# A change to a kernel

A Trainium2 kernel in raw Bass. Each change is traced through the code before it is run; then its result is given, and at the end why.

## The inputs

From the reference program:

~~~python
D_MODEL = 1024
BATCH = 1
SEQ = 256
DEPTH = 1
ATT_HEADS = 8
ATT_KV_HEADS = 2
ATT_HEAD_DIM = 64
ATT_GROUP = ATT_HEADS // ATT_KV_HEADS
WINDOW = 128
BLOCK = 128
ML_HEADS = 4
ML_HEAD_DIM = 128
ML_CHUNK = 64
CONV_WIDTH = 4
MEM_LEN = 256
X_HEADS = 4
X_HEAD_DIM = 128
N_GROUPS = 4
EXPERTS_PER_GROUP = 8
N_EXPERTS = N_GROUPS * EXPERTS_PER_GROUP
TOP_K = 2
D_EXPERT = 512
MOE_BLOCK = 128
EPS = 1e-6
ATT_Q = ATT_HEADS * ATT_HEAD_DIM
ATT_KV = ATT_KV_HEADS * ATT_HEAD_DIM
ML_W = ML_HEADS * ML_HEAD_DIM
MIX_WIDTH = ATT_Q + ML_W
IN_SPLITS = [ATT_Q, ATT_KV, ATT_KV, 2 * ML_W, ML_W, ML_W, 2 * ML_HEADS]
IN_COLS = sum(IN_SPLITS)
IN_OFFSETS = [int(v) for v in np.cumsum(IN_SPLITS)[:-1]]
DEPTH_2 = 2
N_MIXERS = 4
D_FF = 2816
REL_BUCKETS = 32
REL_MAX_DIST = 2048
REL_HEADS = 8
A_HEADS = 8
A_HEAD_DIM = D_MODEL // A_HEADS
IDX_HEADS = 8
IDX_DIM = 64
TOPK_MAX = 256
Q_BLOCK = 128
A_IN = 3 * D_MODEL + IDX_HEADS * IDX_DIM + IDX_DIM + IDX_HEADS
B_CHUNK = 128
B_GROUPS = 8
def setup_inputs(seed=0):
    out = dict(first_inputs(seed))
    for name, value in second_inputs(seed + 1).items():
        if name != "x":
            out[name + "_2"] = value
    return out
def setup_inputs(seed=0):
    import zlib
    import numpy as np
    out = dict(_drawn_inputs(seed))
    spreads = {}
    factors = {'norm_cross': 8.0,
     'norm_mem': 4.162,
     'b_router_group': 16.131,
     'b_router_expert': 4.452,
     'b_b_in_2': 4.06,
     'b_ln_g_2': 3.416,
     'b_ln_b_2': 8.0,
     'norm_ffn': 3.106,
     'b_b_sp_2': 3.334}
    for name, (base, spread) in spreads.items():
        noise = np.random.default_rng([zlib.crc32(name.encode()), seed]).standard_normal(out[name].shape)
        drawn = base * np.exp(spread * noise) if base else spread * noise
        out[name] = __import__('jax').numpy.asarray(drawn.astype(out[name].dtype))
    for name, factor in factors.items():
        out[name] = (out[name] * factor).astype(out[name].dtype)
    return out
~~~

## The kernel

This version passes the check below. Parts that the changes do not touch are left out, as marked.

~~~python
import itertools
import numpy as np
import concourse.bass as bass
from concourse import mybir
from contextlib import ExitStack
F32 = mybir.dt.float32
F32R = mybir.dt.float32r
I32 = mybir.dt.int32
ALU = mybir.AluOpType
ACT = mybir.ActivationFunctionType
AX = mybir.AxisListType
NEG = -1.0e30
# ... lines 13 to 17 left out
CONST_AT = {"ident": (0, 128), "upper": (128, 512), "eye": (640, 512), "causal": (1152, 512),
            "iota": (1664, 32), "ones": (1696, 128), "alibi": (1828, 2048), "places": (3876, 256),
            "before": (4132, 32), "slot": (4164, 8), "ranks": (4172, 128), "odd": (4300, 32)}
CONST_W = 4332
KEPT_W = 1828
# ... lines 23 to 29 stand in the diff
def shape_constants():
    p = np.arange(128)[:, None]
    s = np.arange(256)[None, :]
    c = np.zeros((128, CONST_W), np.float32)
    def put(name, a):
        o, n = CONST_AT[name]
        c[:, o:o + n] = a.reshape(128, n)
    put("ident", np.eye(128))
# ... lines 38 to 43 left out
    put("iota", np.broadcast_to(np.arange(32), (128, 32)))
    put("places", np.broadcast_to(np.arange(256), (128, 256)))
    put("before", np.broadcast_to(np.arange(32) - 64, (128, 32)))
    put("slot", np.concatenate([128 * np.arange(4), 128 * (np.arange(4) % 2)])[None, :] + p + 1)
    put("ones", np.ones((128, 128)))
    put("ranks", np.broadcast_to(np.concatenate([np.arange(64) + 1, np.arange(64) + 513]), (128, 128)))
    put("odd", np.broadcast_to(4 * (np.arange(32) % 2), (128, 32)))
# ... lines 51 to 57 left out
class Signal:
    def __init__(self, sem, known, step=1):
        self.sem, self.known, self.step, self.n, self.now = sem, known, step, 0, {}
    def up(self, name):
        assert name not in self.now, name
        self.n += self.step
        self.now[name] = self.n
        return self.sem, self.step
    def at(self, name):
        assert not self.known or name in self.known, name
        return self.sem, self.known.get(name, self.step)
# ... lines 69 to 72 left out
def weight_parts():
# ... lines 74 to 83 left out
    def ffn(name, i, j):
# ... lines 85 to 116 left out
    rows, columns = ((0, 0), (512, 0)), ((0, 0), (0, 512))
# ... lines 118 to 143 left out
    ffn("f3", 1, 1)
# ... lines 145 to 153 left out
    buffer, left, after, extra = {}, {}, {}, {}
# ... lines 155 to 161 left out
        after[j] = None
# ... lines 163 to 166 left out
OPEN = ("w4", "pa", "w0", "w1", "pe", "w2", "wh0", "wl0", "pf", "pb", "pc", "w3", "pd", "pg", "wh1", "wl1", "wh2", "wl2",
# ... lines 168 to 171 left out
def expert_places(first, n):
    at, oldest = {}, list(OPEN)
    for x in range(n):
        some = OPEN if x < n - 40 else STEADY if x < n - 6 else LAST
        at[first + x] = next(p for p in oldest if p in some)
        oldest.remove(at[first + x])
# ... lines 178 to 184 stand in the diff
class Kernel:
    def __init__(self, nc, ctx, a, out, counts):
        self.nc, self.a, self.out = nc, a, out
        self.base = -(-nc.sbuf_base // 32) * 32
# ... lines 189 to 192 left out
        self.first, self.memory, self.cross, self.moe, self.f0, self.A, self.f1, self.f2, self.B, self.f3, self.end = [
            Stage(make, n) for n in STAGES]
        self.rest = Stage(make, "rest")
        self.w_hi, self.w_lo, self.w_used = make("w_hi"), make("w_lo"), make("w_used")
        self.d = {n: make("d_" + n, 16) for n in LANDINGS}
        self.parts, self.at = weight_parts()
        first, f0 = self.at["moe"], self.at["f0"]
        place, ring = expert_places(first, f0 - first)
        place.update({i: f"w{i % RING}" for i in range(first)})
        place.update({i: ring[(i - f0) % RING] for i in range(f0, len(self.parts))})
        self.lands = place
# ... lines 204 to 207 left out
        self.expert = range(first, f0)
        self.part_at = [0] + list(itertools.accumulate(128 * nk * w for nk, w, _ in self.parts))
        split = [i for i in range(len(self.parts)) if i not in self.expert]
        self.buffer, self.left, self.after, self.extra = split_plan(split, self.at["a_out"])
        for x in range(SPLIT):
            self.left[f0 + x] = max(i for i in self.expert if place[i][0:2] in ("wh", "wl") and int(place[i][2]) == self.buffer[f0 + x])
        at = self.place
        self.cst = at("cst", 0, KEPT_W)
        self.gcol = at("gcol", 1832, 128)
        self.rows = at("rows", 1960, 128)
        self.X = at("X", 2088, 2, 1024)
        self.xtmp = at("xtmp", 4136, 2, 512)
        self.small = at("small", 5160, 512)
        self.ring = at("ring", 5672, RING, PART)
        self.XT = (at("XTh", 15912, 8, 256, dtype=F32R), at("XTl", 17960, 8, 256, dtype=F32R))
        self.wh = at("wh", 20008, SPLIT, PART, dtype=F32R)
        self.wl = at("wl", 26152, SPLIT, PART, dtype=F32R)
        self.PS = ctx.enter_context(nc.psum_tensor("PS", [128, 4096], F32))
        self.xn_d = nc.dram_tensor("xn_d", (256, 1024), F32, kind="Internal").ap()
        self.y_d = nc.dram_tensor("y_d", (512, 1024), F32, kind="Internal").ap()
        self.toep = nc.dram_tensor("toep", (8, 128, 512), F32, kind="Internal").ap()
        self.ident, self.iota, self.ones = [self.const(n) for n in ("ident", "iota", "ones")]
        late = self.cst[:, CONST_AT["eye"][0]:CONST_AT["eye"][0] + LATE_W]
        self.late, self.places, self.before, self.slot = late, late[:, 0:256], late[:, 256:288], late[:, 288:296]
        self.ranks, self.odd = late[:, 296:424], late[:, 424:456]
# ... lines 233 to 235 left out
        self.tiny_at = 0
# ... lines 237 to 239 left out
        self.mx, self.dn, self.esk, self.lf, self.gi, self.ga = [tiny(16) for _ in range(6)]
# ... lines 241 to 248 left out
        here = self.here
        self.MT = (here("MTh", 0, 8, 256, dtype=F32R), here("MTl", 2048, 8, 256, dtype=F32R))
        self.mem, self.memg = here("mem", 4096, 2, 1024), here("memg", 6144, 2, 1024)
        self.xs1, self.gmix = here("xs1", 8192, 2, 1024), here("gmix", 10240, 1024)
        self.gmem = here("gmem", 18464, 1024)
# ... lines 254 to 263 left out
        self.crow, self.sel = here("crow", 13344, 256)[0:4, :], here("sel", 13600, 512)[0:4, :]
# ... lines 265 to 277 left out
        self.PT = [here(f"PT{x}", 256 * x, 256, dtype=F32R) for x in T]
# ... lines 279 to 282 left out
        self.y = (here("yh", 2048, 1024, dtype=F32R), here("yl", 3072, 1024, dtype=F32R))
        self.gfin = here("gfin", 13344, 1024)
        self.Z, self.none = at("Z", 4648, 4, 32), at("none", 4912, 64)
        self.rt, self.both = at("rt", 4776, 2, 36), at("both", 4848, 2, 32, dtype=F32R)
        self.lists2 = at("ints2", 4976, 64, dtype=I32)
        self.six2, self.gix2 = self.lists2[:, 0:32], self.lists2[:, 32:64]
        self.wr, self.wrg_flat = here("wr", 6176, 8, 36), here("wrg", 6464, 384)
        self.wrg = self.wrg_flat[:, 0:288].rearrange("p (k n) -> p k n", n=36)
        self.xgT = (here("xgT0", 6144, 8, 128), here("xgT1", 7168, 8, 128))
        self.Rk, self.H = at("Rk", 4136, 4, 128, dtype=F32R), at("H", 4648, 2, 128)
        self.rest_Rk, self.H0 = here("rest_Rk", 7168, 4, 128, dtype=F32R), here("H0", 7680, 2, 128)
        self.odp, self.odg = here("odp", 7936, 4, 16, dtype=F32R), here("odg", 8000, 4, 32)
        self.o12p = here("o12p", 20512, 4, 16)
        self.wk = here("wk", 20512, 4, 2, 32)
        self.ints, self.tok = here("ints", 20776, 72, dtype=I32), here("tok", 20848, 16)
        self.gseat = here("gseat", 20864, 32)
        self.rseat, self.most = self.gseat[:, 16:32], self.ints[:, 64:65]
        self.upper_r = at("upper_r", 4136, 2, 256, dtype=F32R)
        self.xcol = at("xcol", 15912, 8, 256)
        self.yr = here("yr", 2048, 2, 1024)
        self.rest_x, self.gs = at("rest_x", 17960, 1024), at("gs", 18984, 512)
        self.od = at("od", 19496, 2, 4, 32, dtype=F32R)
        self.yy = [here(f"yy{x}", 1024 * x, 1024) for x in range(4)]
        self.parks = {"pa": here("pa", 12320, PART), "pb": here("pb", 14368, PART), "pc": here("pc", 16416, PART),
                      "pd": here("pd", 18464, PART), "pe": here("pe", 8224, PART), "pf": here("pf", 10272, PART),
# ... lines 308 to 313 left out
        self.hT = (here("hTh", 2048, 22, 256, dtype=F32R), here("hTl", 7680, 22, 256, dtype=F32R))
        self.xg_ = here("xg_", 18864, 2, 1024)
        self.gain = self.xtmp.rearrange("p a b -> p (a b)")
        self.qA, self.kA = here("qA", 0, 8, 256), here("kA", 2048, 8, 256)
        self.pa = (here("probs0", 0, 1024), here("probs1", 1024, 2048))
        self.vA = here("vA", 4096, 2, 1024)
        self.qi, self.ki, self.ki2 = here("qi", 6144, 4, 256), here("ki", 7168, 256), here("ki2", 7424, 256)
# ... lines 321 to 325 left out
        self.ident_r = here("ident_r", 14976, 128, dtype=F32R)
        self.mk = (here("mk0", 15104, 128, dtype=F32R), here("mk1", 15232, 256, dtype=F32R))
        self.more_a = (here("more_ah", 6144, PART, dtype=F32R), here("more_al", 8192, PART, dtype=F32R))
        self.uT, self.vv = here("uT", 0, 24, 256), here("vv", 6144, 6, 2, 512)
        self.yT = (here("yTh", 6144, 24, 256, dtype=F32R), here("yTl", 0, 24, 256, dtype=F32R))
# ... lines 331 to 336 left out
    def place(self, name, o, *dims, dtype=F32):
        n = int(np.prod(dims))
        assert self.base + 4 * (o + n) <= self.nc.sbuf_usable_end, name
        return self.nc.alloc_sbuf_tensor_at(name, [128, *dims], dtype, offset=self.base + 4 * o).ap()
    def here(self, name, o, *dims, dtype=F32):
        return self.place(name, A0 + o, *dims, dtype=dtype)
    def const(self, name):
        o, n = CONST_AT[name]
        return self.cst[:, o:o + n]
    def tiny(self, n):
        o, self.tiny_at = self.tiny_at, self.tiny_at + n
        assert self.tiny_at <= 512
        return self.small[:, o:o + n]
    def bank(self, b, n=512, o=0):
        return self.PS[:, b * 512 + o:b * 512 + o + n]
    def col(self, name, k=0, n=1):
        o = GAIN[name] + k
        return self.gcol[:, o:o + n]
    def raw(self, i):
        n, p = self.parts[i][0] * self.parts[i][1], self.lands[i]
        return (self.parks[p] if p in self.parks else self.ring[:, int(p[1]), :])[:, 0:n]
    def landing(self, i):
        return self.d[self.lands[i]]
# ... lines 360 to 367 left out
def wide(x, n, m):
    return x.unsqueeze(2).broadcast_to([128, n, m])
def opened(k, place):
    m, c = k.first, k.cross
    if place == "pa":
# ... lines 373 to 388 left out
def load_part(sp, k, i):
# ... lines 390 to 392 left out
    if j is not None:
        sp.wait_ge(*(k.w_used if j in k.expert else k.w_lo).at(j))
    elif i in k.expert:
        for ready in opened(k, k.lands[i]):
            sp.wait_ge(*ready)
    sp.dma_start(k.raw(i), k.part_in(i)).then_inc(*k.landing(i).up(i))
def split_hi(s, k, i):
# ... lines 400 to 404 left out
    s.activation(k.pieces(i)[0], k.raw(i), ACT.Copy).then_inc(*k.w_hi.up(i))
# ... lines 406 to 412 left out
def split_half_hi(s, k, i, x):
    s.wait_ge(*(k.landing(i).at(i) if x else k.d[f"half{i}"].at(i)))
    s.activation(k.pieces(i)[0][:, HALVES[x]], k.raw(i)[:, HALVES[x]], ACT.Copy).then_inc(
# ... lines 416 to 430 left out
def add_rows(v, k, m, name, t, nn, b, scale=None):
# ... lines 432 to 438 left out
def enter_half(pe, k, m, t, nn, h, xg=None):
# ... lines 440 to 443 left out
        mm = pe.transpose(k.bank(entry_bank(h, t, nn), 128, 128 * j), src[:, t, o:o + 128], k.ident)
    mm.then_inc(*m.pe.up(f"xt{t}.{nn}"))
def enter_tensor(pe, k, m, t, h, xg=None):
    for nn in T:
        enter_half(pe, k, m, t, nn, h, xg)
def enter_gain(v, k, m, t, nn, ready, landed=None, gain=None, xg=None, x=None):
    if (t, nn) == (0, 0):
        v.wait_ge(*(k.d["gain"].at(m.name) if landed is None else landed))
    v.wait_ge(*ready)
    o = 512 * nn
    v.tensor_tensor((k.xg_ if xg is None else xg)[:, t, o:o + 512], (k.X if x is None else x)[:, t, o:o + 512],
                    (k.gain if gain is None else gain)[:, o:o + 512], ALU.mult).then_inc(*m.v.up(f"xg{t}.{nn}"))
def enter_high(s, k, m, t, h, xt=None, halves=T):
    for nn in halves:
        s.wait_ge(*m.pe.at(f"xt{t}.{nn}"))
        s.activation((k.XT if xt is None else xt)[0][:, 4 * nn:4 * nn + 4, 128 * t:128 * t + 128],
                     k.bank(entry_bank(h, t, nn)).rearrange("p (k i) -> p k i", k=4), ACT.Copy).then_inc(
            *m.s.up(f"xh{t}.{nn}"))
def enter_scalar(s, k, m, t, h, ready, xg=None):
# ... lines 463 to 468 left out
        mm = pe.transpose(k.bank(2 * t + nn, 128, 128 * j), k.X[:, t, o:o + 128], k.ident)
    mm.then_inc(*k.moe.pe.up(f"xt{t}.{nn}"))
def plain_copy(s, k, t, nn):
    s.wait_ge(*k.moe.pe.at(f"xt{t}.{nn}"))
    s.activation(k.xcol[:, 4 * nn:4 * nn + 4, 128 * t:128 * t + 128],
                 k.bank(2 * t + nn).rearrange("p (k i) -> p k i", k=4), ACT.Copy).then_inc(*k.moe.s.up(f"xc{t}.{nn}"))
# ... lines 475 to 477 left out
def enter_squares(s, k, m, t, ready, xg=None):
    s.wait_ge(*ready)
# ... lines 480 to 482 left out
    for nn in halves:
# ... lines 484 to 500 left out
def load_gain(g, k, m, row, used):
    g.wait_ge(*used)
    g.dma_start(k.gain, row.rearrange("(a n) -> a n", a=1).broadcast_to([128, 1024])).then_inc(
        *k.d["gain"].up(m.name))
def first_rows(pe, k, m, i, h):
    def rows(t, k0, k1):
# ... lines 507 to 518 left out
    for p in T:
        pe.wait_ge(*m.v.at(f"xl1.{p}"))
        rows(1, 4 * p, 4 * p + 4).then_inc(*k.w_used.up(i + p))
# ... lines 522 to 541 left out
        for nn in T:
# ... lines 543 to 608 left out
        pe.matmul(k.bank(b, 128), lhsT=left, rhs=right, start=True, stop=True)
def first_tensor(pe, k):
    m, PS, bank, XT, MT, M = k.first, k.PS, k.bank, k.XT, k.MT, k.memory
    pe.wait_ge(*m.v.at("warm"))
    warm(pe, k, k.warm, k.warm, 7, 10)
    pe.wait_ge(*k.d["ident"].at("ident"))
# ... lines 615 to 630 left out
    pe.wait_ge(*k.w_lo.at(1))
    opening(0, 6, 8)
    for p in T:
        pe.wait_ge(*m.v.at(f"xl1.{p}"))
# ... lines 635 to 641 stand in the diff
    pe.wait_ge(*m.v.at("diag1"))
    for t in T:
        mm = pe.matmul(bank(3, 128, 128 * t), lhsT=k.ones, rhs=k.diag[:, t, :], start=True, stop=True)
    mm.then_inc(*m.pe.up("rb"))
    pe.wait_ge(*m.v.at("gc"))
# ... lines 647 to 656 left out
    for t in T:
        pe.transpose(bank(3, 128, 128 * t), k.vT[:, 128 * t:128 * t + 128], k.ident)
    for t in T:
        mm = pe.transpose(bank(3, 8, 256 + 8 * t), k.gT[0:8, 128 * t:128 * t + 128], k.ident[0:8, 0:8])
# ... lines 661 to 669 left out
    def turn(t, b, n0):
        for n in range(n0, n0 + 8):
            h, j = (n, 0) if t == 0 else (n // 2, n % 2)
            mm = pe.transpose(PS[:, 512 * b + 128 * (n - n0):512 * b + 128 * (n - n0 + 1)],
                              k.L[t][:, h, 128 * j:128 * j + 128], k.ident)
# ... lines 675 to 694 left out
        mm = pe.matmul(bank(7, 128, 128 * t), lhsT=k.ones, rhs=k.diagm[:, t, :], start=True, stop=True)
# ... lines 696 to 712 left out
    pe.wait_ge(*k.d["cst"].at("cst"))
    for j in T:
        pe.matmul(PS[0:4, 3584:3840], lhsT=gi3[:, j, 0:4], rhs=k.eye[:, j, :], start=j == 0, stop=False)
        mm = pe.matmul(PS[0:4, 3584:3840], lhsT=nlf[:, j, :], rhs=k.upper[:, j, :], start=False, stop=j == 1)
    mm.then_inc(*m.pe.up("crow"))
    rows = [(2, 0, 0, 512), (3, 1, 0, 512)]
# ... lines 719 to 722 left out
    pe.wait_ge(*k.d["sel"].at("sel"))
    for h in range(4):
        mm = pe.matmul(PS[:, 2048 + 256 * h:2304 + 256 * h], lhsT=k.sel[:, 128 * h:128 * h + 128], rhs=k.crow,
                       start=True, stop=True)
# ... lines 727 to 739 left out
        mm = pe.matmul(PS[:, 256 * h:256 * h + 256], lhsT=k.cv[:, h, 128:256], rhs=k.cv[:, 4 + h, :], start=True,
                       stop=True)
# ... lines 742 to 865 left out
        for nn in T:
# ... lines 867 to 879 left out
    for nn in T:
        plain_half(pe, k, 0, nn)
    last(1, 1)
def first_vector(v, k):
    m, PS, bank, XT, M, c = k.first, k.PS, k.bank, k.XT, k.memory, k.cross
# ... lines 885 to 887 left out
    def scaled(t):
        for nn in T:
            enter_gain(v, k, m, t, nn, k.d[f"x{t}"].at(t), k.d["gmix"].at("gmix"), k.gmix, k.xs1)
# ... lines 891 to 901 left out
        enter_mean(v, k, m, t)
    for t in T:
        v.wait_ge(*m.g.at(f"rs{t}"))
        v.tensor_scalar(k.diag[:, t, :], k.ident, k.rstd[:, t:t + 1], None, ALU.mult).then_inc(*m.v.up(f"diag{t}"))
# ... lines 906 to 912 stand in the diff
    for t in T:
        for nn in T:
            enter_gain(v, k, M, t, nn, k.d["mem"].at("mem"), k.d["gmem"].at("gmem"), k.gmem, k.memg, k.mem)
    enter_low(v, k, M, 0, MEM_BANKS, k.MT)
# ... lines 917 to 931 left out
    ga3 = k.ga[:, 0:8].rearrange("p (t g) -> p t g", t=2)
    v.wait_ge(*k.d["b"].at("alibi"))
    v.tensor_tensor(gi3, bank(3, 16, 256).rearrange("p (t g) -> p t g", t=2),
                    k.bgate.unsqueeze(1).broadcast_to([128, 2, 8]), ALU.add).then_inc(*m.v.up("gi"))
    v.wait_ge(*m.v.at("gi"))
    v.scalar_tensor_tensor(ga3, fpre, -1.0, fpre, ALU.mult, ALU.max).then_inc(*m.v.up("ga"))
    v.tensor_scalar(lf3, fpre, 0.0, None, ALU.min).then_inc(*m.v.up("lf0"))
    for t in T:
        v.wait_ge(*M.g.at(f"rs{t}"))
        v.tensor_scalar(k.diagm[:, t, :], k.ident, k.rstdm[:, t:t + 1], None, ALU.mult).then_inc(*m.v.up(f"diagm{t}"))
# ... lines 942 to 976 left out
        v.tensor_scalar(k.cv[:, b, :], k.qkT[:, b, 1:257], k.col("convw", b), k.col("convb", b), ALU.mult,
                        ALU.add).then_inc(*m.v.up(f"cv{b}.0"))
        for j in range(1, 4):
            v.wait_ge(*m.v.at(f"cv{b}.{j - 1}"))
            v.scalar_tensor_tensor(k.cv[:, b, :], k.qkT[:, b, 1 + j:257 + j], k.col("convw", 8 * j + b), k.cv[:, b, :],
                                   ALU.mult, ALU.add).then_inc(*m.v.up(f"cv{b}.{j}"))
# ... lines 983 to 1032 left out
    v.wait_ge(*k.d["ga"].at("ga"))
# ... lines 1034 to 1068 left out
    v.wait_ge(*k.d["gl"].at("gl"))
# ... lines 1070 to 1144 left out
    v.wait_ge(*k.d["wr"].at("wre"))
    v.memset(k.wrg_flat[:, 288:384], 0.0)
    v.tensor_tensor(k.wrg, k.wr, wide(k.col("ffn", 0, 8), 8, 36), ALU.mult).then_inc(*k.moe.v.up("wrg"))
# ... lines 1148 to 1151 left out
        for nn in T:
# ... lines 1153 to 1155 left out
def first_scalar(s, k):
    m, PS, bank, a, XT, M, c = k.first, k.PS, k.bank, k.a, k.XT, k.memory, k.cross
    s.dma_start(k.gmix, a["norm_mix"].broadcast_to([128, 1024])).then_inc(*k.d["gmix"].up("gmix"))
    s.dma_start(k.rows[0:8, :], a["conv_b"][0].rearrange("(k p) -> k p", p=128)).then_inc(*k.d["rows"].up("convb"))
    s.dma_start(k.rows[8:40, :], a["conv_w"][0].rearrange("w (k p) -> (w k) p", p=128)).then_inc(
# ... lines 1161 to 1174 left out
    s.activation(k.frow, PS[0:8, 3072:3584], ACT.Copy).then_inc(*m.s.up("frow"))
    split_hi(s, k, k.after[i + 1])
    for t in T:
        s.wait_ge(*m.g.at(f"rs{t}"))
        s.wait_ge(*k.w_used.at(i + 1))
        s.activation(k.vm[:, t, :], bank(4 + t), ACT.Copy, scale=k.rstd[:, t:t + 1]).then_inc(*m.s.up(f"vm{t}"))
# ... lines 1181 to 1183 left out
    for t in T:
        s.activation(k.memg[:, t, :], k.mem[:, t, :], ACT.Square, accum_out=k.ssm[:, t:t + 1]).then_inc(
# ... lines 1186 to 1188 left out
    s.wait_ge(*m.v.at("ga"))
# ... lines 1190 to 1203 left out
    def turned(t, b, n0):
        s.wait_ge(*m.pe.at(f"pt{t}.{n0}"))
        s.activation(k.pT[:, n0:n0 + 8, :].rearrange("p a b -> p (a b)"), PS[:, 512 * b:512 * b + 1024],
                     ACT.Copy).then_inc(*m.s.up(f"pT{t}.{n0}"))
# ... lines 1208 to 1217 left out
    s.activation(k.crow, PS[0:4, 3584:3840], ACT.Copy).then_inc(*m.s.up("crow"))
# ... lines 1219 to 1238 left out
    for n in range(3):
        s.wait_ge(*m.pe.at(f"st{n}"))
        s.activation(k.pT[:, 4 * n:4 * n + 4, :].rearrange("p a b -> p (a b)"), bank(TURNED[n]), ACT.Copy).then_inc(
            *m.s.up(f"sT{n}"))
    s.wait_ge(*M.g.at("rs1"))
    for t in T:
        s.activation(k.vc[:, t, :], bank(2 + t), ACT.Copy, scale=k.rstdm[:, t:t + 1]).then_inc(*m.s.up(f"vc{t}"))
    split_hi(s, k, k.after[i + 13])
    split_hi(s, k, k.after[i + 14])
    for t in T:
        s.wait_ge(*m.pe.at(f"at{t}"))
        s.activation(XT[0][:, 0:4, 128 * t:128 * t + 128], bank(2 + t).rearrange("p (k i) -> p k i", k=4),
                     ACT.Copy).then_inc(*m.s.up(f"ah{t}"))
# ... lines 1252 to 1260 left out
    for t in T:
        s.wait_ge(*m.pe.at(f"ht{t}"))
        s.activation(XT[0][:, 4:8, 128 * t:128 * t + 128], bank(2 + t).rearrange("p (k i) -> p k i", k=4),
                     ACT.Copy).then_inc(*m.s.up(f"hh{t}"))
    i = k.at["out"]
    split_hi(s, k, k.after[i + 1])
    enter_scalar(s, k, c, 0, CROSS_BANKS, c.v.at("x0.1"), k.xsc)
    split_hi(s, k, k.after[i + 2])
    split_hi(s, k, k.after[i + 3])
    enter_scalar(s, k, c, 1, CROSS_BANKS, c.v.at("x1.1"), k.xsc)
    i = k.at["cq"]
    def row(t):
        s.wait_ge(*(k.w_used.at(i + 1) if t else c.pe.at("q0")))
        s.activation(k.qrow[:, t, :], bank(t), ACT.Copy).then_inc(*c.s.up(f"q{t}"))
    row(0)
    split_hi(s, k, k.after[i])
    s.wait_ge(*k.d["toep"].at("toep"))
    s.activation(k.upper_r, k.upper, ACT.Copy).then_inc(*k.moe.s.up("upper"))
# ... lines 1279 to 1287 left out
    def high(t):
        s.wait_ge(*c.pe.at(f"o{t}"))
        s.activation(XT[0][:, 0:4, 128 * t:128 * t + 128], bank(t).rearrange("p (h s) -> p h s", h=4),
                     ACT.Copy).then_inc(*c.s.up(f"oh{t}"))
    high(0)
    s.wait_ge(*c.pe.at("pt1"))
    s.activation(k.pcT[:, 1].rearrange("p a b -> p (a b)"), PS[:, 3072:4096], ACT.Copy).then_inc(*c.s.up("pT1"))
    high(1)
    moe_squares(s, k, 0)
    for nn in T:
        plain_copy(s, k, 0, nn)
def first_gpsimd(g, k):
    m, a, M, c = k.first, k.a, k.memory, k.cross
# ... lines 1301 to 1307 stand in the diff
                           ("bre", k.brout[:, 4:36], a["b_router_expert"].broadcast_to([128, 32]))):
        g.dma_start(dst, src).then_inc(*k.d["b"].up(name))
    enter_gpsimd(g, k, m)
    g.wait_ge(*m.pe.at("gc"))
    g.dma_start(k.alibi_flat, a["cst"][:, KEPT_W:KEPT_W + 2048]).then_inc(*k.d["b"].up("alibi"))
    g.dma_start(k.attg, a["norm_att_out"].broadcast_to([128, 512])).then_inc(*k.d["ga"].up("ga"))
    g.wait_ge(*m.s.at("frow"))
    g.dma_start(k.toep, k.frow.unsqueeze(1).broadcast_to([8, 128, 512])).then_inc(*k.d["toep"].up("toep"))
    g.dma_start(k.mlg, a["norm_ml_out"].broadcast_to([128, 512])).then_inc(*k.d["gl"].up("gl"))
    enter_gpsimd(g, k, M, k.rstdm)
    g.wait_ge(*m.pe.at("sc1"))
    g.dma_start(k.sel, a["hot"][32:36]).then_inc(*k.d["sel"].up("sel"))
    g.wait_ge(*m.pe.at("pt1.8"))
    g.dma_start(k.gcross, a["norm_cross"].broadcast_to([128, 1024])).then_inc(*k.d["gc"].up("gc"))
    g.wait_ge(*m.pe.at("crow"))
    g.dma_start(k.late, a["cst"][:, LATE_AT:LATE_AT + LATE_W]).then_inc(*k.d["late"].up("late"))
# ... lines 1324 to 1326 left out
    g.dma_start(k.wr[:, :, 0:4], a["w_router_group"][0].rearrange("(k p) n -> p k n", p=128)).then_inc(
        *k.d["wr"].up("wrg"))
    g.dma_start(k.wr[:, :, 4:36], a["w_router_expert"][0].rearrange("(k p) n -> p k n", p=128)).then_inc(
        *k.d["wr"].up("wre"))
# ... lines 1331 to 1335 left out
def first_sync(sp, k):
    a = k.a
    sp.dma_start(k.X[:, 0, :], a["x"][0, 0:128, :]).then_inc(*k.d["x0"].up(0))
    sp.dma_start(k.cst[:, 0:128], a["cst"][:, 0:128]).then_inc(*k.d["ident"].up("ident"))
# ... lines 1340 to 1343 left out
    sp.dma_start(k.X[:, 1, :], a["x"][0, 128:256, :]).then_inc(*k.d["x1"].up(1))
    load_part(sp, k, 2)
    ones = CONST_AT["iota"][0]
    sp.dma_start(k.cst[:, ones:KEPT_W], a["cst"][:, ones:KEPT_W]).then_inc(*k.d["ones"].up("ones"))
    load_part(sp, k, 3)
    sp.dma_start(k.gmem, a["norm_mem"].broadcast_to([128, 1024])).then_inc(*k.d["gmem"].up("gmem"))
    sp.dma_start(k.mem, a["mem"][0].rearrange("(t p) n -> p t n", p=128)).then_inc(*k.d["mem"].up("mem"))
    load_part(sp, k, 4)
    sp.dma_start(k.cst[:, 128:ones], a["cst"][:, 128:ones]).then_inc(*k.d["cst"].up("cst"))
    for i in range(5, k.at["moe"]):
        load_part(sp, k, i)
def moe_tensor(pe, k):
    m, bank = k.moe, k.bank
# ... lines 1357 to 1369 left out
    pe.wait_ge(*k.d["late"].at("late"))
# ... lines 1371 to 1373 left out
    for t, nn in ((1, 0), (1, 1), (0, 1), (0, 0)):
# ... lines 1375 to 1382 left out
        mm = pe.matmul(bank(0, 32, 32 * t), lhsT=k.upper_r[:, j, 128 * t:128 * t + 128], rhs=k.both[:, j, :],
                       start=False, stop=(t, j) == (1, 1))
    mm.then_inc(*m.pe.up("ranks"))
    for j in range(2):
        mm = pe.matmul(bank(1, 32), lhsT=k.upper_r[:, 0, 128:256], rhs=k.both[:, j, :], start=j == 0, stop=j == 1)
# ... lines 1388 to 1406 left out
        mm = pe.matmul(k.bank(2, 16), lhsT=k.Rk[:, q, :], rhs=k.odp[:, q, :], start=q == 0, stop=q == 3)
# ... lines 1408 to 1411 left out
        mm = pe.matmul(k.bank(3, 32), lhsT=k.Rk[:, q, :].bitcast(F32), rhs=k.odg[:, q, :], start=q == 0, stop=q == 3)
# ... lines 1413 to 1417 left out
        mm = pe.matmul(out, lhsT=k.rest_Rk[:, q, :], rhs=od[:, q], start=q == 0, stop=q == 3)
    mm.then_inc(*m.pe.up(p + "slots"))
def experts_tensor(pe, k):
    m, bank = k.moe, k.bank
    def turn_h(j):
        pe.wait_ge(*m.v.at(f"pr{j}"))
        for x in range(4):
            mm = pe.transpose(bank(1, 128, 128 * x), k.hr_[:, 128 * x:128 * x + 128], k.ident)
        mm.then_inc(*m.pe.up(f"ht{j}"))
    def wide_part(kind, j, p, b):
# ... lines 1428 to 1430 left out
        for n in range(4):
            kk = 4 * p + n
            for x in T:
                i, o = k.at[kind, 2 * j + x][p], slice(64 * x, 64 * x + 64)
# ... lines 1435 to 1438 left out
    def down(j, nn):
# ... lines 1440 to 1442 left out
        for n in range(4):
            for x in T:
                i, o = k.at["down", 2 * j + x][nn], slice(64 * x, 64 * x + 64)
# ... lines 1446 to 1449 left out
    def combine(j, nn):
        for x, ready in ((0, m.s.at(f"yh{j}.{nn}")), (1, m.v.at(f"yl{j}.{nn}"))):
            pe.wait_ge(*ready)
            for t in T:
                mm = pe.matmul(bank(4 + 2 * t + nn), lhsT=k.PT[j % 2][:, 128 * t:128 * t + 128],
                               rhs=k.y[x][:, 512 * nn:512 * nn + 512], start=False, stop=(j, x) == (15, 1))
                if (j, x) == (15, 1):
# ... lines 1457 to 1462 stand in the diff
            pe.wait_ge(*m.s.at(f"si{j - 1}"))
        wide_part("gate", j, 0, 0)
        if j:
            turn_h(j - 1)
# ... lines 1467 to 1476 left out
            pe.wait_ge(*m.v.at(f"PT{j - 1}"))
            for nn in T:
                combine(j - 1, nn)
        if j < 15:
# ... lines 1481 to 1489 stand in the diff
    warm(pe, k, k.ones, k.upper[:, 0, 0:128], 1, 4)
    combine(15, 0)
    down(15, 1)
    enter_half(pe, k, f, 0, 0, 0)
    enter_half(pe, k, f, 1, 0, 0)
    warm(pe, k, k.ones, k.upper[:, 0, 0:128], 1, 3)
    combine(15, 1)
    i = k.at["f0"]
    def rows(t, k0, k1):
# ... lines 1499 to 1502 left out
    pe.wait_ge(*m.s.at("x0.0"))
    pe.wait_ge(*k.w_lo.at("f0"))
    rows(0, 0, 2)
    pe.wait_ge(*k.w_lo.at(i))
    rows(0, 2, 4)
    enter_half(pe, k, f, 0, 1, 0)
    pe.wait_ge(*f.v.at("xl1.0"))
    pe.wait_ge(*m.s.at("x0.1"))
    rows(1, 0, 4).then_inc(*k.w_used.up(i))
# ... lines 1512 to 1514 left out
    rows(0, 4, 8)
    pe.wait_ge(*f.v.at("xl1.1"))
    rows(1, 4, 8).then_inc(*k.w_used.up(i + 1))
def moe_vector(v, k):
    m, bank = k.moe, k.bank
    st, wk = k.st, k.wk
    v.wait_ge(*k.d["late"].at("late"))
# ... lines 1522 to 1527 left out
    gl = k.rt[:, :, 0:4]
    oh, ex = wk[:, 0, :, 0:4], k.gx
    el, o1, o2 = wk[:, 1, :, :], wk[:, 2, :, :], wk[:, 3, :, :]
    def first_hit(p, ready, vals, n, hit, best, mark=ALU.is_equal):
        io, before = [x[:, 0:n].unsqueeze(1).broadcast_to([128, 2, n]) for x in (k.iota, k.before)]
        v.wait_ge(*m.v.at(ready))
# ... lines 1534 to 1543 left out
    v.tensor_tensor(ex, gl, wide(g1, 2, 4), ALU.subtract).then_inc(*m.v.up("gx"))
# ... lines 1545 to 1561 left out
    v.tensor_tensor(Z0.rearrange("p (q t) x -> p q t x", q=2), o12[:, :, :, 0:2],
                    cum[:, :, 0:2].unsqueeze(1).broadcast_to([128, 2, 2, 2]), ALU.mult).then_inc(*m.v.up("oz0"))
# ... lines 1564 to 1584 left out
    v.tensor_copy(k.most, k.df[:, 4:5]).then_inc(*m.v.up("most"))
# ... lines 1586 to 1592 left out
def slots_ranks(v, k, m, ready, ranks, out, p=""):
    v.wait_ge(*ready)
    v.tensor_tensor(out, ranks.unsqueeze(1).broadcast_to([128, 4, 128]), wide(k.rk, 4, 128), ALU.is_equal).then_inc(
# ... lines 1596 to 1607 left out
def seats_second(v, k, j):
    v.wait_ge(*k.moe.pe.at(f"xt{j}.1g"))
    v.tensor_tensor(k.xgT[j % 2][:, 4:8, :], k.bank(3).rearrange("p (k i) -> p k i", k=4),
                    wide(k.col("ffn", 4, 4), 4, 128), ALU.mult).then_inc(*k.moe.v.up(f"xc{j}.1g"))
# ... lines 1612 to 1622 left out
def experts_vector(v, k):
    m, bank = k.moe, k.bank
    def places(j):
        if j >= 2:
            v.wait_ge(*m.pe.at(f"c{j - 2}"))
        v.tensor_scalar(k.PT[j % 2], k.places, k.tok[:, j:j + 1], None, ALU.is_equal).then_inc(*m.v.up(f"PT{j}"))
    def low(j, nn):
        o = slice(512 * nn, 512 * nn + 512)
        v.wait_ge(*m.s.at(f"yh{j}.{nn}"))
        v.scalar_tensor_tensor(k.y[1][:, o], bank(2 + nn), k.gseat[:, j:j + 1], k.y[0][:, o].bitcast(F32), ALU.mult,
                               ALU.subtract).then_inc(*m.v.up(f"yl{j}.{nn}"))
    tokens_out(v, k, 1)
    slots_lists(v, k, m, k.tok)
    v.wait_ge(*m.pe.at("gates"))
    v.tensor_copy(k.gseat, k.bank(3, 32)).then_inc(*m.v.up("gseat"))
    v.wait_ge(*m.v.at("lists"))
    v.wait_ge(*m.v.at("gseat"))
    for j in PAIRS:
# ... lines 1641 to 1647 left out
            tokens_out(v, k, j + 2)
        v.wait_ge(*m.s.at(f"si{j}"))
        v.wait_ge(*k.w_used.at(k.at["up", 2 * j + 1][1]))
        if j:
# ... lines 1652 to 1664 stand in the diff
        h, l = [y[:, HALVES[x]] for y in k.pieces(a)]
        v.wait_ge(*k.w_hi.at(a if x else "f0"))
        v.tensor_tensor(l, k.raw(a)[:, HALVES[x]], h.bitcast(F32), ALU.subtract).then_inc(*k.w_lo.up(a if x else "f0"))
    low(15, 0)
# ... lines 1669 to 1681 left out
def gates_vector(v, k):
# ... lines 1683 to 1689 left out
    v.tensor_scalar(g1, e1, 1.0, None, ALU.add).then_inc(*m.v.up("ga"))
    v.wait_ge(*m.v.at("ga"))
    v.reciprocal(g1, g1).then_inc(*m.v.up("gb"))
    v.wait_ge(*m.v.at("gb"))
    v.tensor_tensor(g1, g1, g2, ALU.mult).then_inc(*m.v.up("gc"))
    v.wait_ge(*m.v.at("gc"))
# ... lines 1696 to 1708 left out
def experts_scalar(s, k):
    m, bank = k.moe, k.bank
    s.wait_ge(*m.v.at("gseat"))
    def high(j, nn):
# ... lines 1713 to 1715 left out
        s.activation(k.y[0][:, 512 * nn:512 * nn + 512], bank(2 + nn), ACT.Copy,
                     scale=k.gseat[:, j:j + 1]).then_inc(*m.s.up(f"yh{j}.{nn}"))
    def turned(j):
# ... lines 1719 to 1721 left out
        s.activation(k.hT_.rearrange("p k i -> p (k i)"), bank(1), ACT.Copy).then_inc(*m.s.up(f"hc{j}"))
    for j in PAIRS:
# ... lines 1724 to 1728 left out
        s.activation(k.sg, bank(0), ACT.Silu, scale=k.rseat[:, j:j + 1]).then_inc(*m.s.up(f"si{j}"))
        if j:
            high(j - 1, 0)
            high(j - 1, 1)
        if j < 15:
            seats_first(s, k, j + 1)
    f, (a, b, c) = k.f0, range(k.at["f0"], k.at["f0"] + SPLIT)
# ... lines 1736 to 1741 stand in the diff
    residual(1, 0)
    s.wait_ge(*k.w_used.at(k.left[a]))
    s.wait_ge(*k.landing(a).at(a))
    for x in T:
        s.activation(k.pieces(a)[0][:, HALVES[x]], k.raw(a)[:, HALVES[x]], ACT.Copy).then_inc(
            *k.w_hi.up(a if x else "f0"))
# ... lines 1748 to 1755 left out
    split_hi(s, k, c)
def moe_gpsimd(g, k):
    m = k.moe
    enter_gpsimd(g, k, m)
# ... lines 1760 to 1769 stand in the diff
    xT = k.yr[:, 1, :]
    pe.wait_ge(*k.moe.s.at("xc0.0g"))
    pe.wait_ge(*k.moe.v.at("xc0.1g"))
    for b, e, n in ROUNDS:
# ... lines 1774 to 1780 left out
        for j in range(8):
            mm = pe.transpose(bank(2 + j // 4, 128, 128 * (j % 4)), k.rest_x[:, 128 * j:128 * j + 128], k.ident)
# ... lines 1783 to 1793 left out
        for j in range(4):
            mm = pe.transpose(bank(2, 128, 128 * j), k.gs[:, 128 * j:128 * j + 128], k.ident)
# ... lines 1796 to 1804 left out
    for t in T:
        pe.wait_ge(*m.v.at(f"xy{t}.1"))
        for nn in T:
            mm = pe.matmul(bank(4 + 2 * t + nn), lhsT=k.ident, rhs=k.yy[t][:, 512 * nn:512 * nn + 512], start=False,
# ... lines 1809 to 1811 left out
def rest_vector(v, k):
    m, bank = k.rest, k.bank
    xT, odd = k.yr[:, 1, :], k.df[:, 0:4]
    v.wait_ge(*k.d["gn"].at("gn"))
# ... lines 1816 to 1847 left out
def rest_scalar(s, k):
    m = k.rest
    for t in T:
        s.wait_ge(*m.v.at(f"xg{t}"))
        s.activation(k.xsm[:, t, :], k.xsm[:, t, :], ACT.Copy, scale=k.rstd[:, t:t + 1]).then_inc(*m.s.up(f"xn{t}"))
# ... lines 1853 to 1857 left out
def rest_gpsimd(g, k):
    m = k.rest
    g.dma_start(k.gffn, k.a["norm_ffn"].broadcast_to([128, 1024])).then_inc(*k.d["gn"].up("gn"))
    g.dma_start(k.y_d, k.a["zero"].broadcast_to([512, 1024])).then_inc(*k.d["zero"].up("zero"))
    g.wait_ge(*k.d["zero"].at("zero"))
    for t in T:
        g.wait_ge(*m.s.at(f"xn{t}"))
    g.dma_start(k.xn_d.rearrange("(t p) n -> p t n", p=128), k.xsm).then_inc(*k.d["xn"].up("xn"))
    g.wait_ge(*k.d["xn"].at("xn"))
# ... lines 1867 to 1883 left out
def rest_sync(sp, k):
    m = k.rest
    sp.wait_ge(*k.d["xn"].at("xn"))
# ... lines 1887 to 1899 left out
def moe_settled(eng, k):
    eng.wait_ge(*k.moe.v.at("most"))
# ... lines 1902 to 1909 left out
def moe_end_vector(v, k):
    m = k.f0
    for t in T:
        v.wait_ge(*m.s.at(f"sq{t}"))
        v.tensor_tensor(k.X[:, t, :], k.X[:, t, :], k.gfin, ALU.mult).then_inc(*m.v.up(f"xf{t}"))
# ... lines 1915 to 1980 left out
def ffn_scalar(s, k, m, i, h, nxt, factor):
    g = 4 - h
    def turn(c, b):
        for t in T:
            s.wait_ge(*m.pe.at(f"ht{c}.{t}"))
            s.activation(k.hT[0][:, 2 * c:2 * c + 2, 128 * t:128 * t + 128],
                         k.bank(b + t, 256).rearrange("p (k i) -> p k i", k=2), ACT.Copy).then_inc(
# ... lines 1988 to 2010 left out
        for nn in range(2):
# ... lines 2012 to 2032 left out
def a_tensor(pe, k, nxt):
    m, PS, XT, bank = k.A, k.PS, k.XT, k.bank
# ... lines 2035 to 2039 left out
        mm = pe.matmul(bank(3, 128, 128 * t), lhsT=k.ones, rhs=k.diag[:, t, :], start=True, stop=True)
# ... lines 2041 to 2044 left out
        mm = cols_of(pe, k, 2, XT, kk, k.weights(i + 4), kk, 0, 72, kk == 0, kk == 7)
# ... lines 2046 to 2057 left out
    pe.wait_ge(*m.v.at("ki"))
    for t in T:
        mm = pe.transpose(bank(3, 8, 8 * t), k.ki[64:72, 128 * t:128 * t + 128], k.ident[64:72, 64:72])
    mm.then_inc(*m.pe.up("wi"))
    pe.wait_ge(*m.v.at("va1"))
    pe.wait_ge(*k.d["ki"].at("ki"))
# ... lines 2064 to 2075 left out
    def scores(t):
        n = 512 // A_W[t]
        pe.wait_ge(*m.s.at("ident"))
# ... lines 2079 to 2123 left out
        nn = p // 2
# ... lines 2125 to 2145 left out
def a_vector(v, k, nxt):
    m, PS, XT, bank = k.A, k.PS, k.XT, k.bank
    i = k.at["a_in"]
    v.wait_ge(*m.g.at("rs1"))
    for t in T:
        v.tensor_scalar(k.diag[:, t, :], k.ident, k.rstd[:, t:t + 1], None, ALU.mult).then_inc(
# ... lines 2152 to 2168 left out
    v.tensor_tensor(k.ki[0:72, :], PS[0:72, 1024:1280], k.rb[0:72, :], ALU.mult).then_inc(*m.v.up("ki"))
# ... lines 2170 to 2172 left out
    rel = k.La
    def index(t, n):
        h = 8 * t + head_at(n)
        if n == 0:
            v.wait_ge(*m.s.at(f"re{t}.0"))
            v.wait_ge(*m.v.at("wi"))
            v.tensor_scalar(k.sc[t], rel[t][:, 0, :], k.wi[:, h:h + 1], None, ALU.mult).then_inc(*m.v.up(f"ix{t}.0"))
# ... lines 2180 to 2183 left out
        v.scalar_tensor_tensor(k.sc[t], rel[t][:, n, :], k.wi[:, h:h + 1], k.sc[t], ALU.mult, ALU.add).then_inc(
# ... lines 2185 to 2237 left out
    def logits(t, x):
# ... lines 2239 to 2241 left out
        v.wait_ge(*k.d["bt"].at(1))
# ... lines 2243 to 2277 left out
    for nn in T:
# ... lines 2279 to 2293 left out
def a_scalar(s, k, nxt):
# ... lines 2295 to 2305 left out
    def turned(t, b, n0):
        s.wait_ge(*m.pe.at(f"pt{t}.{n0}"))
        s.activation(k.pa[t][:, 128 * n0:128 * n0 + 1024], PS[:, 512 * b:512 * b + 1024], ACT.Copy).then_inc(
            *m.s.up(f"pa{t}.{n0}"))
    def high(t):
        s.wait_ge(*m.pe.at(f"o{t}"))
        s.activation(XT[0][:, :, 128 * t:128 * t + 128],
                     PS[:, 1024 * t:1024 * t + 1024].rearrange("p (h s) -> p h s", h=8), ACT.Copy).then_inc(
# ... lines 2314 to 2317 left out
    s.activation(k.ident_r, k.ident, ACT.Copy).then_inc(*m.s.up("ident"))
# ... lines 2319 to 2345 left out
def a_gpsimd(g, k):
    m = k.A
    g.wait_ge(*k.f0.v.at("x1.1"))
    for t in T:
        src = bass.AP(tensor=k.toep.tensor, offset=255 - 128 * t, ap=[[511, 128], [65536, 8], [1, A_W[t]]])
        g.dma_start(k.BT[t], src).then_inc(*k.d["bt"].up(t))
    enter_gpsimd(g, k, m)
    load_gain(g, k, k.f1, k.a["norm_g_2"][0, 2], m.v.at("xg1.1"))
    g.wait_ge(*m.v.at("ki"))
    g.dma_start(k.ki2[64:128, :], k.ki[0:64, :]).then_inc(*k.d["ki"].up("ki"))
B_BANKS = ((4, 5), (6, 7), (2, 3), (0, 1))
MIXED_AFTER = {1: (0, 1), 2: (2,), 3: (3,), 4: (4, 5)}
def b_tensor(pe, k, nxt):
    m, bank, XT = k.B, k.bank, k.XT
# ... lines 2360 to 2367 left out
    pe.transpose(bank(2, 72), k.rows[0:72, :], k.ident[0:72, 0:72]).then_inc(*m.pe.up("bcol"))
    pe.wait_ge(*m.v.at("diag1"))
    for t in T:
        mm = pe.matmul(bank(3, 128, 128 * t), lhsT=k.ones, rhs=k.diagb[:, t, :], start=True, stop=True)
# ... lines 2372 to 2417 left out
def b_vector(v, k, nxt):
    m, bank = k.B, k.bank
    i = k.at["b_in"]
    v.wait_ge(*m.g.at("rs1"))
    for t in T:
        v.tensor_scalar(k.diagb[:, t, :], k.ident, k.rstd[:, t:t + 1], None, ALU.mult).then_inc(*m.v.up(f"diag{t}"))
    for n in range(6):
        split_lo(v, k, k.after[i + 2 * n])
        if n == 0:
            for q in T:
                v.wait_ge(*m.pe.at(f"wst{q}"))
                v.tensor_tensor(k.wst[:, 4 * q:4 * q + 4, :], bank(q).rearrange("p (k i) -> p k i", k=4),
                                k.upper[:, 0, 0:128].unsqueeze(1).broadcast_to([128, 4, 128]), ALU.mult).then_inc(
# ... lines 2431 to 2535 left out
def b_scalar(s, k, nxt):
    m = k.B
    i = k.at["b_in"]
    for n in range(6):
# ... lines 2540 to 2544 left out
        if n == 1:
            s.wait_ge(*m.pe.at("wsum"))
            s.activation(k.wsum.rearrange("p a b -> p (a b)"), k.PS[:, 0:1024], ACT.Copy).then_inc(*m.s.up("wsum"))
# ... lines 2548 to 2554 left out
    def high(n):
        s.wait_ge(*m.v.at(f"y{n}"))
        s.activation(k.yT[0][:, 4 * n:4 * n + 4, :], k.uT[:, 4 * n:4 * n + 4, :], ACT.Copy).then_inc(*m.s.up(f"yh{n}"))
# ... lines 2558 to 2573 left out
def b_gpsimd(g, k):
    m, a = k.B, k.a
    g.wait_ge(*k.f2.v.at("x1.1"))
    g.dma_start(k.wsp, a["b_w_sp_2"][0].rearrange("g t s -> t g s")).then_inc(*k.d["wsp"].up("wsp"))
    for n, src in enumerate((a["b_b_in_2"][0, 0:3072], a["b_ln_g_2"][0], a["b_ln_b_2"][0])):
        g.dma_start(k.rows[24 * n:24 * n + 24, :], src.rearrange("(c p) -> c p", p=128)).then_inc(*k.d["bcol"].up(n))
    g.dma_start(k.bv, a["b_b_in_2"][:, 3072:6144].broadcast_to([128, 3072])).then_inc(*k.d["bv"].up("bv"))
    enter_gpsimd(g, k, m)
    g.wait_ge(*m.pe.at("xt1.1"))
    g.dma_start(k.bsp, a["b_b_sp_2"].rearrange("o c s -> o (c s)").broadcast_to([128, 1024])).then_inc(
# ... lines 2584 to 2589 left out
def tensor_program(pe, k):
# ... lines 2591 to 2594 left out
    most = pe.value_load(k.most[0:1, :])
# ... lines 2596 to 2601 left out
    ffn_tensor(pe, k, k.f0, k.at["f0"], 0, k.A)
# ... lines 2603 to 2607 left out
def vector_program(v, k):
# ... lines 2609 to 2612 left out
    most = v.value_load(k.most[0:1, :])
# ... lines 2614 to 2634 left out
def scalar_program(s, k):
# ... lines 2636 to 2649 left out
    s.wait_ge(*k.f3.v.at("x0.1"))
    s.activation(k.junke[:, 0, :], k.X[:, 0, :], ACT.Square, accum_out=k.ss[:, 0:1]).then_inc(*m.s.up("sq0"))
    for nn, total in enumerate((k.ss, k.ss2)):
        o = slice(512 * nn, 512 * nn + 512)
        s.wait_ge(*k.f3.v.at(f"x1.{nn}"))
# ... lines 2655 to 2658 left out
    s.activation(k.xg_[:, 1, 512:1024], k.xg_[:, 1, 512:1024], ACT.Copy, scale=k.rstd[:, 1:2]).then_inc(
# ... lines 2660 to 2721 left out
def kernel(**inputs):
    import concourse.bacc as _bacc
    from concourse.bass_utils import run_bass_kernel_spmd as _run
    cst, hot = shape_constants()
    arrays = {"in_" + name: np.ascontiguousarray(inputs[name]) for name in _NAMES}
    arrays.update(in_cst=cst, in_hot=hot, in_zero=np.zeros((1, 1024), np.float32), in_wt=packed_weights(inputs))
# ... lines 2728 to 2736 left out
~~~

## The check

Each version is built for the chip and then run in the instruction-level simulator with its race detector on. The run must end, and the outputs must be finite and agree with the reference within bounds. A version can fail by a data race, a semaphore race, a deadlock, NaN or inf, wrong values, a read of memory that it has not written, or a refusal by the build. The simulator fills memory that was never written with NaN and refuses most reads of bytes that still belong to an earlier tile.

## Change 1, to the kernel above

~~~diff
--- before.py
+++ after.py
@@ -23,7 +23,7 @@
 LATE_AT, LATE_W = 3876, 456
 SEATS = 64
 PAIRS = range(16)
-GAIN = {"convb": 0, "convw": 8, "ffn": 40}
+GAIN = {"convb": 0, "convw": 8, "ffn": 40, "fin": 48, "f0": 56}
 T = range(2)
 def head_at(n):
     return 2 * (n % 4) + n // 4
@@ -178,7 +178,7 @@
         oldest.append(at[first + x])
     return at, [p for p in oldest if p in RINGS]
 STAGES = ("first", "memory", "cross", "moe", "f0", "A", "f1", "f2", "B", "f3", "end")
-LANDINGS = ("ident", "cst", "rows", "x0", "x1", "rel", "ones", "mem", "b", "toep", "sel", "gmix", "gmem", "ga", "gl", "gc", "late", "gf", "gn", "gcn", "wr", "xn", "zero", "bt", "ki",
+LANDINGS = ("ident", "cst", "rows", "x0", "x1", "rel", "ones", "mem", "b", "toep", "sel", "gmix", "gmem", "ga", "gl", "gc", "late", "gn", "gcn", "wr", "xn", "zero", "bt", "ki",
             "wsp", "bsp", "bcol", "bv", "gain", "out", "out2", "w0", "half0", "half1", "pa", "pb", "pc", "pd", "pe", "pf", "pg", "xh", "xl", "wh0", "wl0", "wh1", "wl1", "wh2", "wl2", "w1", "w2", "w3", "w4",
             "rest_xg", "rest_w", "rest_yd", "rest_yy")
 A0 = 32296
@@ -635,7 +635,7 @@
         opening(1, 4 * p, 4 * p + 4).then_inc(*k.w_used.up(i + p))
     pe.wait_ge(*k.d["rows"].at("convw"))
     pe.wait_ge(*k.d["gcn"].at("gcn"))
-    pe.transpose(bank(7, 48), k.rows[0:48, :], k.ident[0:48, 0:48]).then_inc(*m.pe.up("gc"))
+    pe.transpose(bank(7, 64), k.rows[0:64, :], k.ident[0:64, 0:64]).then_inc(*m.pe.up("gc"))
     pe.wait_ge(*k.d["rel"].at("hot"))
     pe.matmul(PS[0:8, 3072:3584], lhsT=k.rtab[0:32, :], rhs=k.hot, start=True, stop=True).then_inc(*m.pe.up("frow"))
     pe.wait_ge(*k.d["ones"].at("ones"))
@@ -906,7 +906,7 @@
     v.tensor_scalar(k.rh, k.rstd, 0.5, None, ALU.mult).then_inc(*m.v.up("rh"))
     split_lo(v, k, k.after[i])
     v.wait_ge(*m.pe.at("gc"))
-    v.tensor_copy(k.gcol[:, 0:48], bank(7, 48)).then_inc(*m.v.up("gc"))
+    v.tensor_copy(k.gcol[:, 0:64], bank(7, 64)).then_inc(*m.v.up("gc"))
     split_lo(v, k, k.after[i + 1])
     v.wait_ge(*m.pe.at("rb"))
     v.tensor_copy(k.rb1, bank(3, 256)).then_inc(*m.v.up("rb"))
@@ -1301,7 +1301,9 @@
     g.dma_start(k.rtab[0:32, :], a["rel_table_2"]).then_inc(*k.d["rel"].up("rtab"))
     g.dma_start(k.hot, a["hot"][0:32]).then_inc(*k.d["rel"].up("hot"))
     g.wait_ge(*k.landing(1).at(1))
-    g.dma_start(k.rows[40:48, :], a["norm_ffn"][0].rearrange("(k p) -> k p", p=128)).then_inc(*k.d["gcn"].up("gcn"))
+    g.dma_start(k.rows[40:48, :], a["norm_ffn"][0].rearrange("(k p) -> k p", p=128)).then_inc(*k.d["gcn"].up("ffn"))
+    g.dma_start(k.rows[48:56, :], a["norm_final"].rearrange("(k p) -> k p", p=128)).then_inc(*k.d["gcn"].up("fin"))
+    g.dma_start(k.rows[56:64, :], a["norm_g_2"][0, 0].rearrange("(k p) -> k p", p=128)).then_inc(*k.d["gcn"].up("gcn"))
     for name, dst, src in (("sink", k.sink, a["att_sinks"].broadcast_to([128, 8])),
                            ("bgate", k.bgate, a["b_gates"].broadcast_to([128, 8])),
                            ("brg", k.brout[:, 0:4], a["b_router_group"].broadcast_to([128, 4])),
@@ -1457,6 +1459,11 @@
                     mm.then_inc(*m.pe.up(f"c{t}.{nn}"))
         if j < 15 and nn:
             mm.then_inc(*m.pe.up(f"c{j}"))
+    def spread(name, nn, ready):
+        pe.wait_ge(*ready)
+        for x in range(4):
+            mm = pe.transpose(bank(0, 128, 128 * x), k.col(name, 4 * nn + x).broadcast_to([128, 128]), k.ident)
+        mm.then_inc(*m.pe.up(f"{name}{nn}"))
     for j in PAIRS:
         pe.wait_ge(*m.s.at(f"xc{j}.0g"))
         if j:
@@ -1481,9 +1488,14 @@
             if j == 0:
                 pe.wait_ge(*m.v.at("gseat"))
             tokens_in(pe, k, j + 1)
+        else:
+            spread("fin", 0, m.s.at("si15"))
         wide_part("up", j, 1, 1)
     f = k.f0
+    spread("fin", 1, m.s.at("fin0"))
     turn_h(15)
+    spread("f0", 0, m.s.at("fin1"))
+    spread("f0", 1, m.v.at("gain0"))
     pe.wait_ge(*m.s.at("hc15"))
     pe.wait_ge(*m.v.at("PT15"))
     down(15, 0)
@@ -1652,13 +1664,15 @@
             v.wait_ge(*m.pe.at(f"ht{j - 1}"))
         v.scalar_tensor_tensor(k.hr_, bank(1), k.rseat[:, j:j + 1], k.sg, ALU.mult, ALU.mult).then_inc(*m.v.up(f"pr{j}"))
         if j == 15:
-            v.wait_ge(*k.d["gf"].at("gf"))
-            v.wait_ge(*k.d["gain"].at("f0"))
-            v.tensor_tensor(k.gain, k.gain, k.gfin, ALU.mult).then_inc(*m.v.up("gain"))
+            for nn in T:
+                o = slice(512 * nn, 512 * nn + 512)
+                v.wait_ge(*m.s.at(f"fin{nn}"))
+                v.wait_ge(*m.pe.at(f"f0{nn}"))
+                v.tensor_tensor(k.gain[:, o], bank(0), k.gfin[:, o], ALU.mult).then_inc(*m.v.up(f"gain{nn}"))
     f, (a, b, c) = k.f0, range(k.at["f0"], k.at["f0"] + SPLIT)
     def entered(t, nn):
         o = slice(512 * nn, 512 * nn + 512)
-        v.wait_ge(*m.v.at("gain"))
+        v.wait_ge(*m.v.at("gain1"))
         v.wait_ge(*m.pe.at(f"c{t}.{nn}"))
         v.tensor_tensor(k.xg_[:, t, o], bank(4 + 2 * t + nn), k.gain[:, o], ALU.mult).then_inc(*f.v.up(f"xg{t}.{nn}"))
     def split_low(x):
@@ -1736,6 +1750,10 @@
     def residual(t, nn):
         s.wait_ge(*f.v.at(f"xg{t}.{nn}"))
         s.activation(k.X[:, t, 512 * nn:512 * nn + 512], bank(4 + 2 * t + nn), ACT.Copy).then_inc(*m.s.up(f"x{t}.{nn}"))
+    s.wait_ge(*k.w_used.at(max(i for i in k.expert if k.lands[i] == "pa")))
+    for nn in T:
+        s.wait_ge(*m.pe.at(f"fin{nn}"))
+        s.activation(k.gfin[:, 512 * nn:512 * nn + 512], bank(0), ACT.Copy).then_inc(*m.s.up(f"fin{nn}"))
     turned(15)
     high(15, 0)
     residual(0, 0)
@@ -1760,10 +1778,6 @@
 def experts_gpsimd(g, k):
     m = k.moe
     g.wait_ge(*k.d["toep"].at("toep"))
-    load_gain(g, k, k.f0, k.a["norm_g_2"][0, 0], m.pe.at("xt15.1g"))
-    g.wait_ge(*k.w_used.at(max(i for i in k.expert if k.lands[i] == "pa")))
-    g.dma_start(k.gfin, k.a["norm_final"].rearrange("(a n) -> a n", a=1).broadcast_to([128, 1024])).then_inc(
-        *k.d["gf"].up("gf"))
 ROUNDS = [(b, e, 32 * b + e) for b in T for e in range(32)]
 def rest_tensor(pe, k):
     m, bank = k.rest, k.bank
~~~

### Trace

1. The diff, hunk by hunk.
- `GAIN` gains "fin": 48 and "f0": 56, which are columns of `gcol`.
- `LANDINGS` loses "gf".
- PE transposes `rows[0:64]` into `bank(7, 64)`, where it took 48 rows before.
- VectorE copies 64 columns into `gcol`.
- GpSimd issues three DMAs on `d["gcn"]`, named ffn, fin and gcn, into rows 40:48, 48:56 and 56:64.
- PE gets `spread`, four transposes into bank 0 and one `m.pe` increment. It is called for fin0 inside pair 15, then for fin1, f00 and f01 around `turn_h(15)`.
- VectorE builds `gain` in halves from bank 0 and `gfin`, raising gain0 and gain1. `entered` waits for gain1.
- ScalarE copies bank 0 into `gfin`, raising fin0 and fin1.
- `experts_gpsimd` loses both gain loads.

2. Rows and `gcn`. Rows 0:8, 8:40, 40:48, 48:56 and 56:64 make 64 with no gap. Both vectors hold 1024 values, so each gives 8 rows of 128. PE waits `k.d["gcn"].at("gcn")`. That name is raised third, so the value is 3 × 16 = 48. Could DMAs sharing one semaphore satisfy it early? The Trainium skill warns that an intermediate count can be met by a mixture of transfers. Here 48 is the full total of all three, so every row has landed. The `rows` signal is waited under "convw" as before.

3. Shapes. `rows[0:64,:]` is [64,128] and `ident[0:64,0:64]` matches, so the output is [128,64] inside bank 7. The copy fills `gcol[:, 0:64]`. The buffer spans 1832 to 1960, 128 columns, so 64 fit. Column 48+k on partition p holds norm_final[128k+p]. PE executes `pe.wait_ge(*m.v.at("gc"))` in `first_tensor`, long before `spread` reads these columns. The next printed reload of `rows` is in stage B.

4. What `spread` computes. Its input is a [128,1] column broadcast with step 0 to [128,128]. `in.T @ identity` gives out[i,j] = col[j] on every partition i. With x = 0..3 and nn = 0, columns 0..511 hold values 0..511. With nn = 1, column index 4+x gives values 512..1023. The operand is fp32 SBUF, its partitions come from dim 0, and each output is 128 columns of one bank. The repeated element is a read, not a write. The values agree with the removed broadcast DMAs.

5. Bank 0 before the first spread. `wide_part("gate", j, 0, 0)` accumulates there and `s.activation(k.sg, bank(0), ACT.Silu...)` reads it. Can fin0 overwrite gate 15? `spread("fin", 0, m.s.at("si15"))` waits for that read. Can the wait hang? On ScalarE si15 precedes `high(14, 0)`. PE's `combine(14, nn)` stands before the spread and needs yh14.0, so si15 has already fired by then. The following `wide_part("up", 15, 1, 1)` goes to bank 1.

6. The chain, by hand.
- PE: si15, spread fin0, up part 1, wait s.fin0, spread fin1, turn_h(15) (waits pr15), wait s.fin1, spread f00, wait v.gain0, spread f01, down(15,0).
- ScalarE: si15, high(14,0), high(14,1), w_used of the last "pa" part, wait pe.fin0, copy, wait pe.fin1, copy, `turned(15)`.
- VectorE: pr15 (waits si15 and the last up part), s.fin0 and pe.f00, gain0, s.fin1 and pe.f01, gain1.

pr15 needs only si15, up part 1 and ht14, all ahead of it. fin1 on ScalarE needs PE's fin1, which comes before turn_h(15). gain0 needs f00, which needs s.fin1. f01 needs gain0. No printed edge points back. Every bank 0 overwrite waits for its last reader: fin1 on s.fin0, f00 on s.fin1, f01 on gain0.

7. The "pa" wait. Could ScalarE wait for a part that PE consumes only after spread fin1? That would be a cycle if the last "pa" part belonged to down(15, ·). `STEADY` and `LAST` are left out. In the old code VectorE waited for gf before `low(15, 0)`, hence before down(15,1), so down(15,1) cannot hold "pa". Only down(15,0) remains. The code restricts the last 40 parts to `STEADY` and the last 6 to `LAST`. The printed lines do not place "pa" there, so this stays an unshown risk rather than a finding.

8. `gfin` bytes. It spans 13344 to 14368, the upper half of "pa" (12320 to 14368). ScalarE's `w_used` wait covers the last PE read of the part. `hT` ends at 7680 + 22·256 = 13312, below it. `moe_end_vector` reads `gfin` with no gf wait of its own. VectorE has by then passed `m.s.at("fin1")`, so that read is ordered.

9. `gain` bytes. `xtmp` spans 4136 to 5160 and lies over `Rk`, `H`, `Z` and `lists2`. The removed load waited for xt15.1g. VectorE's first write now waits for f00, a PE transpose issued after the matmuls that raise xt15.1g. The Trainium skill says matmuls complete in program order, so this wait is at least as strong. Rest-path readers of `lists2` are left out. The old load overwrote the same bytes at the corresponding stage.

10. Removed blocks. The waits that left with them are `gf`, `gain` at f0, xt15.1g and the GpSimd "pa" wait. Steps 8 and 9 replace each. The printed f0 entry is `entered`, which waits gain1; the generic `enter_gain` uses the stage's own name, and no printed line calls it for f0. Later gain loads get counts from the same naming scheme. The toep wait stays.

11. After gain1. `enter_half(pe, k, f, 0, 0, 0)` may reuse bank 0. It needs f's xg, which VectorE makes only after `v.wait_ge(*m.v.at("gain1"))`. That covers the last bank 0 read, and the same wait makes gain visible to VectorE itself.

12. Operand rules. The gain multiply has one PSUM input (bank 0) and one SBUF input, both fp32. `gfin` and `gain` start at partition 0. The names fin0, fin1, f00, f01, gain0 and gain1 are each raised once per signal.

13. Weighing. No certain fault appears. The riskiest access is the repeated reuse of bank 0 by four spreads with readers on two engines. It is closed by `spread`'s `pe.wait_ge(*ready)` with si15, fin0, fin1 and gain0. The residual risk is a cycle through the hidden "pa" placement. The version is expected to pass.

Verdict before the run: it passes the check (chance of passing: 84 in 100).

### Result

The version failed with a data race.

~~~text
RaceCondition: Single-core race (core 0)
WRITE(xg__165) without proper synchronization with prior op READ(ints_133) which is Pool_sequencer instruction #40, but this WRITE is only synchronized with Pool_sequencer instructions through #39.
Prior Instruction I-16815 :  PL TensorLoad wait:S[s_moe_vector]>=39 out=[R[Pool_tmp_load_ints_133_16814]] in=[dt.int32@ints_133_set+64:[[72, 1], [1, 1]]] 
Current Instruction I-13546 : DVE TensorTensor wait:S[s_moe_tensor]>=81 out=[dt.float32@xg__165_set+1536:[[2048, 128], [1, 512]]] in=[dt.float32@PS_set+3584:[[4096, 128], [1, 512]], dt.float32@xtmp_53_set+512:[[1024, 128], [1, 512]]] op=AluOpType.mult  update:S[s_f0_vector]++1
~~~

## Why change 1 failed

Another version passed the same check. Against the failing version:

~~~diff
--- before.py
+++ after.py
@@ -217,7 +217,7 @@
         self.rows = at("rows", 1960, 128)
         self.X = at("X", 2088, 2, 1024)
         self.xtmp = at("xtmp", 4136, 2, 512)
-        self.small = at("small", 5160, 512)
+        self.small = at("small", 5160, 504)
         self.ring = at("ring", 5672, RING, PART)
         self.XT = (at("XTh", 15912, 8, 256, dtype=F32R), at("XTl", 17960, 8, 256, dtype=F32R))
         self.wh = at("wh", 20008, SPLIT, PART, dtype=F32R)
@@ -294,9 +294,9 @@
         self.odp, self.odg = here("odp", 7936, 4, 16, dtype=F32R), here("odg", 8000, 4, 32)
         self.o12p = here("o12p", 20512, 4, 16)
         self.wk = here("wk", 20512, 4, 2, 32)
-        self.ints, self.tok = here("ints", 20776, 72, dtype=I32), here("tok", 20848, 16)
+        self.tok = here("tok", 20848, 16)
         self.gseat = here("gseat", 20864, 32)
-        self.rseat, self.most = self.gseat[:, 16:32], self.ints[:, 64:65]
+        self.rseat, self.most = self.gseat[:, 16:32], at("most", 5664, 8, dtype=I32)[:, 0:1]
         self.upper_r = at("upper_r", 4136, 2, 256, dtype=F32R)
         self.xcol = at("xcol", 15912, 8, 256)
         self.yr = here("yr", 2048, 2, 1024)
@@ -345,7 +345,7 @@
         return self.cst[:, o:o + n]
     def tiny(self, n):
         o, self.tiny_at = self.tiny_at, self.tiny_at + n
-        assert self.tiny_at <= 512
+        assert self.tiny_at <= 504
         return self.small[:, o:o + n]
     def bank(self, b, n=512, o=0):
         return self.PS[:, b * 512 + o:b * 512 + o + n]
~~~

The pair is printed. VectorE's `entered(1, 1)` writes `xg_` elements 1536 to 2047 (`xg__165_set+1536`, 512 wide). `xg_` is `here("xg_", 18864, 2, 1024)`. `ints` is `here("ints", 20776, 72, ...)`, and `most` is its column 64, so it sits at 20840. That is `xg_` element 1976, inside the write. Pool's `TensorLoad` reads that word after `S[s_moe_vector]>=39`, and nothing tells VectorE that the read is done.

Before the change VectorE waited on `k.d["gf"].at("gf")` and `k.d["gain"].at("f0")`, both raised by DMAs that Pool issued. With the load ahead of them on Pool's queue, as is likely (Pool's program is left out), those waits also ordered the load before the write. The new fin, f0 and gain signals involve only PE, ScalarE and VectorE. The message agrees: synchronised through #39, read at #40.

All three repair hunks work together. `small` and the `tiny` assert shrink to 504, ending at 5160 + 504 = 5664, and `most` takes 5664 to 5672, where `ring` begins. The overlap with `xg_` is gone, which is a cure.

The rule comes from the message and the Trainium skill's architecture page: engines run independently, and unsynchronised access to shared memory is a real hazard. A chip with Pool late enough would load float bits as the count. How likely that delay is was not run.

The trace in hindsight. Step 10 went wrong. It listed the removed waits and said of them "Steps 8 and 9 replace each." Those steps checked only the bytes of `gfin` and `gain`. Step 9 also called the new wait "at least as strong" as the removed one. That holds for the PE work of pair 15, but not for Pool: the new wait on f00 comes from PE and carries none of Pool's progress past #39. The waits also carried Pool's progress to VectorE, and no step asked what else Pool had read before those DMAs.

The printed code showed the clash: `self.most` at 20776 + 64 = 20840, `xg_` from 18864 to 20912, `value_load(k.most[0:1, :])` in two engines' programs, and a `moe_settled(eng, k)` written for any engine. After the change, off the rest path, no printed wait between `most` and `entered` is fed by Pool. Pool's own load is not printed, but the shared helper pointed to it.

Step 13 therefore ranked bank 0 as the riskiest access, although the exposed access was the `xg_` write. The cycle that step 7 left open did not block this run: the reported write sits behind `gain1` and `c1.1`, which need the whole chain.

To carry over. When a change removes an engine's last DMAs before a hand-over and the waits on them, list every earlier read on that engine, register loads included, and check whether later writers of those bytes were ordered only through those waits.
